# A change to a kernel

A Trainium2 kernel in raw Bass for eight cores. Each change is traced through the code before it is run; then its result is given, and at the end why.

## The inputs

From the reference program:

~~~python
D_MODEL = 1024
BATCH = 8
SEQ = 2048
DEPTH = 2
DEC_BATCH = 128
DEC_SEQ = 1
D_PLE = 256
EPS = 1e-6
CONV_W = 4
D_A = D_MODEL
A_BLOCKS = 8
A_BLK = D_A // A_BLOCKS
LRU_C = 8.0
D_B = D_MODEL
HD_B = 64
H_B = D_B // HD_B
N_B = 128
G_B = 2
CONV_DIM_B = D_B + 2 * G_B * N_B
CHUNK_B = 128
D_C = 2 * D_MODEL
H_C = 16
DK_C = 128
DV_C = D_C // H_C
HK_C = H_C * DK_C
CHUNK_C = 64
SUB_C = 16
N_AB = (DEPTH + 1) // 2
N_C = DEPTH // 2
IN_AB = 2 * D_A + D_B + CONV_DIM_B + H_B
IN_C = 2 * HK_C + 2 * D_C
F32 = jnp.float32
def setup_inputs(seed: int = 0) -> dict:
    key = jax.random.key(seed)
    ks = jax.random.split(key, 40)
    def nrm(k, shape, s):
        return s * jax.random.normal(k, shape, F32)
    a0 = jax.random.uniform(ks[15], (N_AB, D_A), F32, 0.9, 0.999)
    sa = a0 ** (1.0 / LRU_C)
    a_lam = jnp.log(sa) - jnp.log1p(-sa)
    dt0 = jnp.exp(jax.random.uniform(ks[18], (N_AB, H_B), F32, np.log(1e-3), np.log(0.1)))
    b_dt_bias = dt0 + jnp.log(-jnp.expm1(-dt0))
    b_a_log = jnp.log(jax.random.uniform(ks[19], (N_AB, H_B), F32, 1.0, 16.0))
    return {
        'x_prompt': nrm(ks[0], (BATCH, SEQ, D_MODEL), 1.0),
        'x_sample': nrm(ks[1], (DEC_BATCH, DEC_SEQ, D_MODEL), 1.0),
        'p_prompt': nrm(ks[2], (DEPTH, BATCH, SEQ, D_PLE), 1.0),
        'p_sample': nrm(ks[3], (DEPTH, DEC_BATCH, DEC_SEQ, D_PLE), 1.0),
        'state_a_h': nrm(ks[4], (N_AB, DEC_BATCH, D_A), 0.5),
        'state_a_conv': nrm(ks[5], (N_AB, DEC_BATCH, CONV_W - 1, D_A), 1.0),
        'state_b_ssm': nrm(ks[6], (N_AB, DEC_BATCH, H_B, HD_B, N_B), 0.3),
        'state_b_conv': nrm(ks[7], (N_AB, DEC_BATCH, CONV_W - 1, CONV_DIM_B), 1.0),
        'state_c': nrm(ks[8], (N_C, DEC_BATCH, H_C, DK_C, DV_C), 0.3),
        'norm_w': 1.0 + nrm(ks[9], (DEPTH, D_MODEL), 0.02),
        'norm_f': 1.0 + nrm(ks[10], (D_MODEL,), 0.02),
        'ab_w_in': nrm(ks[11], (N_AB, D_MODEL, IN_AB), D_MODEL ** -0.5),
        'a_conv_w': nrm(ks[12], (N_AB, CONV_W, D_A), 0.5),
        'a_conv_b': nrm(ks[13], (N_AB, D_A), 0.01),
        'a_w_r': nrm(ks[14], (N_AB, A_BLOCKS, A_BLK, A_BLK), A_BLK ** -0.5),
        'a_b_r': nrm(ks[16], (N_AB, D_A), 0.01),
        'a_w_i': nrm(ks[17], (N_AB, A_BLOCKS, A_BLK, A_BLK), A_BLK ** -0.5),
        'a_b_i': nrm(ks[20], (N_AB, D_A), 0.01),
        'a_lam': a_lam,
        'b_conv_w': nrm(ks[21], (N_AB, CONV_W, CONV_DIM_B), 0.5),
        'b_conv_b': nrm(ks[22], (N_AB, CONV_DIM_B), 0.01),
        'b_dt_bias': b_dt_bias,
        'b_a_log': b_a_log,
        'b_d': 1.0 + nrm(ks[23], (N_AB, H_B), 0.02),
        'b_norm_w': 1.0 + nrm(ks[24], (N_AB, D_B), 0.02),
        'ab_w_out': nrm(ks[25], (N_AB, D_A + D_B, D_MODEL), (D_A + D_B) ** -0.5),
        'c_w_in': nrm(ks[26], (N_C, D_MODEL, IN_C), D_MODEL ** -0.5),
        'c_lb': nrm(ks[27], (DEPTH, HK_C), 0.1),
        'c_norm_w': 1.0 + nrm(ks[28], (N_C, D_C), 0.02),
        'c_w_out': nrm(ks[29], (N_C, D_C, D_MODEL), D_C ** -0.5),
        'ple_proj': nrm(ks[30], (DEPTH, D_PLE, D_MODEL), D_PLE ** -0.5),
        'ple_gate': nrm(ks[31], (DEPTH, D_MODEL, D_MODEL), D_MODEL ** -0.5),
    }
~~~

## The kernel

This version passes the check below. Parts that the changes do not touch are left out, as marked.

~~~python
import numpy as np
import concourse.bass as bass
import concourse.mybir as mybir
from concourse.bass_utils import run_bass_kernel_spmd
from contextlib import ExitStack
F32, BF16 = mybir.dt.float32, mybir.dt.bfloat16
AF = mybir.ActivationFunctionType
ALU = mybir.AluOpType
AX = mybir.AxisListType
TH = 1024
NS = 16
NCOL = TH + NS
# ... lines 13 to 28 left out
    def wait_ge(self, sem, name, count):
        if count and self.passed.get(name, 0) < count:
            self.raw.wait_ge(sem, count)
            self.passed[name] = count
class Signal:
    def __init__(self, nc, es, counts, engine, name, step=1):
        self.sem = es.enter_context(nc.semaphore(name))
        self.counts, self.engine, self.name, self.step = counts, engine, name, step
        self.n = 0
    def up(self, *key):
        self.n += self.step
        self.counts.value[(self.name, *key)] = self.n
        self.engine.latest = (self.sem, self.name, self.n)
        return self.sem, self.step
    def at(self, *key):
        return self.sem, self.name, self.counts.look((self.name, *key))
    def close(self):
        self.counts.value[(self.name, "end")] = self.n
class Marks:
# ... lines 48 to 52 left out
    def at(self, *key):
        found = self.counts.value.get(("mark", *key))
        if found is None:
            return None, None, 0
        name, n = found
# ... lines 58 to 64 stand in the diff
        self.held = [None] * 8
    def space(self, first, width):
        pair = self.pairs[first // 2]
        return pair[:, :] if width == 2 else pair[:, 512 * (first % 2):512 * (first % 2) + 512]
    def take(self, *key, group="R"):
        firsts = self.SINGLES[group]
        first = firsts[self.n[group] % len(firsts)]
        self.n[group] += 1
        self.before, self.held[first] = (self.held[first], None), key
        self.counts.value[("bank", *key)] = (first, 1)
        return self.space(first, 1)
    def take_pair(self, group, *key):
        first = self.GROUPS[group][self.n[group] % len(self.GROUPS[group])]
        self.n[group] += 1
        self.before = tuple(self.held[first:first + 2])
# ... lines 80 to 82 left out
    def emptied(self, i=0):
        if self.before[i] is None:
            return None, None, 0
        return self.marks.at("emptied", *self.before[i])
    def of(self, *key):
        return self.space(*(self.counts.look(("bank", *key)) or (0, 2)))
    def empty(self, engine, *key):
        self.marks.put(engine, "emptied", *key)
# ... lines 91 to 95 left out
def weight_order():
    out = []
    for ps in range(2):
        out += [("a_x", 0, ps), ("b_x", 0, ps), ("a_g", 0, ps), ("b_bc", 0, ps), ("a_x", 1, ps), ("a_g", 1, ps), ("b_x", 1, ps)]
        out += [("ab_out", 0, ps), ("b_z", 0, ps), ("ab_out", 1, ps), ("b_z", 1, ps), ("ab_out", 2, ps), ("ab_out", 3, ps)]
        out += [("ple_g", 0, ps), ("ple_p", 0, ps), ("ple_g", 1, ps)]
        for p in range(8):
            if p == 5:
                out += [("c_out", 0, ps), ("c_out", 1, ps)]
            out += [("c_v", p, ps), ("c_g", p, ps), ("c_f", p, ps), ("c_q", p, ps)]
        out += [("c_out", 2, ps), ("c_out", 3, ps)]
        out += [("ple_g", 2, ps), ("ple_p", 1, ps), ("ple_g", 3, ps)]
    return out
def weight_source(D, name, i):
    if name in ("a_x", "a_g"):
        return D["ab_w_in"], 0, 8, (0 if name == "a_x" else 1024) + 512 * i, 512
    if name == "b_x":
        return D["ab_w_in"], 0, 8, 3072 + 512 * i, 512
    if name == "b_bc":
        return D["ab_w_in"], 0, 8, 4096, 512
    if name == "b_z":
        return D["ab_w_in"], 0, 8, 2048 + 512 * i, 512
    if name == "ab_out":
        return D["ab_w_out"], 1024 * (i // 2), 8, 512 * (i % 2), 512
    if name == "c_out":
        return D["c_w_out"], 1024 * (i // 2), 8, 512 * (i % 2), 512
    if name == "ple_g":
        return D["ple_gate"][i // 2], 0, 8, 512 * (i % 2), 512
    if name == "ple_p":
        return D["ple_proj"][i], 0, 2, 0, 1024
    col = {"c_q": 0, "c_f": 2048, "c_v": 4096, "c_g": 6144}[name]
    return D["c_w_in"], 0, 8, col + 256 * i, 256
HEAD = {"g": 0.0, "f": 0.22, "ln": 0.40, "q": 0.42, "fs": 0.34, "hk": 0.60, "hl": 0.62, "exp": 0.75, "hkv": 1.05, "A": 1.16, "hc": 1.20,
        "kv": 1.36, "S": 1.38, "ho": 1.50, "o": 1.74, "hn": 1.95, "fin": 2.05}
def head_order(ps):
# ... lines 131 to 134 left out
    for p in range(8):
        out += [(2 * p - 0.42, "v0", p), (2 * p + 0.58, "v1", p)]
    out += [(9.10 + 0.25 * c, "op", c) for c in range(8)]
# ... lines 138 to 152 stand in the diff
            slots = [ROUND[(at + k) % RING] for k in range(n)]
            at += n
        out.append((slots[0], sorted({held[k] for k in slots if held[k] >= 0})))
        for k in slots:
            held[k] = i
    return out
BLOCK_A = {"dg": -0.50, "x": 0.0, "cv": 0.60, "ri": 1.30, "ag": 1.34, "aa": 1.70, "sq": 1.90, "mix": 2.10}
CONV_B = {"bdg": -0.30, "bx": 0.0, "bcv": 0.80, "bs": 0.85}
def a_order(ps):
    out = [(c + at, st, c) for c in range(8) for st, at in BLOCK_A.items()]
    out += [(0.30 + 0.70 * k + at, st, k) for k in range(12) for st, at in CONV_B.items() if ps == 0 or st != "bs"]
    out += [(6.50, "dt", 0), (6.90, "da", 0)]
# ... lines 165 to 172 stand in the diff
        out += [(0.3, "zs", 0), (0.31, "zs", 1)]
# ... lines 174 to 181 stand in the diff
def seam_order(ps, layer):
    halves = (0, 1) if layer else (1,)
    out = []
# ... lines 185 to 190 left out
    for u in range(2):
        out += [(p0 + 8 * u + c, "pg", u, c) for c in range(8)] + [(p0 + 8 * u + c + 2.5, "sq", u, c) for c in range(8)]
# ... lines 193 to 227 left out
def write_program(counts):
    nc = bass.Bass("TRN2", target_bir_lowering=False)
    D = {k: nc.dram_tensor(k, list(v), F32, kind="ExternalInput").ap() for k, v in IN_SHAPES.items()}
    O = {k: nc.dram_tensor(k, list(v), F32, kind="ExternalOutput").ap() for k, v in OUT_SHAPES.items()}
    scr_bc = nc.dram_tensor("scr_bc", [4, 2048], F32, kind="Internal").ap()
    with ExitStack() as es:
# ... lines 234 to 236 left out
        def signal(engine, name, step=1):
            s = Signal(nc, es, counts, engine, name, step)
            sems[name] = s.sem
            signals.append(s)
            return s
# ... lines 242 to 246 left out
            def take(self, name, shape, dtype=F32):
                size = (2 if dtype == BF16 else 4) * int(np.prod(shape[1:]))
                t = nc.alloc_sbuf_tensor_at(name, list(shape), dtype, offset=self.at)
                self.at += -(-size // 32) * 32
                assert self.at <= nc.sbuf_usable_end, name
                return t
# ... lines 253 to 255 left out
        mle = keep.take("mle", [128, 128])
        mgt = keep.take("mgt", [128, 128])
        onesF = keep.take("onesF", [128, 128])
        identB = keep.take("identB", [128, 128], BF16)
# ... lines 260 to 322 left out
        xbcT = r.take("xbcT", [128, 12, TH], BF16)
# ... lines 324 to 329 left out
        Sb, Rm, Ee, cbm, xtm, btm, xdt, xdt2, ytmp, yy, ynb, ssq = ([] for _ in range(12))
# ... lines 331 to 404 left out
        yo = [r.take(f"yo{i}", [128, 1024]) for i in range(3)]
# ... lines 406 to 413 left out
        sq = r.take("sq", [128, 4, 512], BF16)
# ... lines 415 to 419 left out
        bank = Banks([es.enter_context(nc.psum_tensor(f"pb{i}", [128, 1024], F32)) for i in range(4)], marks, counts)
# ... lines 421 to 423 left out
        def weight_slots(key):
            _, _, kc, _, ncols = weight_source(D, key[0], key[1])
# ... lines 426 to 429 left out
        w_in = [signal(pool, f"w_in{i}", 16) for i in range(RING)]
        def weight(key):
            _, _, kc, _, ncols = weight_source(D, key[0], key[1])
# ... lines 433 to 451 left out
        hS_in = [signal(sp, f"hS_in{i}", 16) for i in range(2)]
        hS_out = [signal(sp, f"hS_out{i}", 16) for i in range(2)]
        y_out = [signal(sp, f"y_out{i}", 16) for i in range(3)]
        st_out = signal(sp, "st_out", 16)
        p_ini, p_x, p_nrm, p_y = (signal(pe, n) for n in ("p_ini", "p_x", "p_nrm", "p_y"))
        p_ax, p_cv, p_ri, p_ag = (signal(pe, n) for n in ("p_ax", "p_cv", "p_ri", "p_ag"))
        p_dt, p_bx, p_bcv, p_xt, p_dec, p_cb, p_seg = (signal(pe, n) for n in ("p_dt", "p_bx", "p_bcv", "p_xt", "p_dec", "p_cb", "p_seg"))
        p_yd, p_yo, p_S, p_z, p_yt = (signal(pe, n) for n in ("p_yd", "p_yo", "p_S", "p_z", "p_yt"))
        p_smp = signal(pe, "p_smp")
        p_out, p_pt, p_pg, p_pp = (signal(pe, n) for n in ("p_out", "p_pt", "p_pg", "p_pp"))
        p_v, p_f, p_q, p_g, p_A, p_kt, p_kv, p_o, p_hn = (
            signal(pe, n) for n in ("p_v", "p_f", "p_q", "p_g", "p_A", "p_kt", "p_kv", "p_o", "p_hn"))
        p_hs = signal(pe, "p_hs")
        p_fin = signal(pe, "p_fin")
        a_dv, a_x, a_sq, a_nrm = (signal(act, n) for n in ("a_dv", "a_x", "a_sq", "a_nrm"))
        a_ax, a_xc, a_ri, a_aa, a_sqrt, a_ag = (signal(act, n) for n in ("a_ax", "a_xc", "a_ri", "a_aa", "a_sqrt", "a_ag"))
        a_dt, a_bx, a_xbc, a_xt, a_dec, a_seg, a_Sb, a_z, a_sqz, a_rz, a_yt = (
            signal(act, n) for n in ("a_dt", "a_bx", "a_xbc", "a_xt", "a_dec", "a_seg", "a_Sb", "a_z", "a_sqz", "a_rz", "a_yt"))
        a_smp = signal(act, "a_smp")
        a_pt, a_hb, a_pg = (signal(act, n) for n in ("a_pt", "a_hb", "a_pg"))
        a_v, a_f, a_q, a_g, a_ln, a_sce, a_e1, a_em, a_kt, a_osq, a_hn, a_rs = (
            signal(act, n) for n in ("a_v", "a_f", "a_q", "a_g", "a_ln", "a_sce", "a_e1", "a_em", "a_kt", "a_osq", "a_hn", "a_rs"))
# ... lines 474 to 480 left out
        d_Rm, d_W, d_xdt, d_y1, d_S, d_yz, d_yn = (signal(dve, n) for n in ("d_Rm", "d_W", "d_xdt", "d_y1", "d_S", "d_yz", "d_yn"))
# ... lines 482 to 500 left out
        def samples_out(ps, name, half):
            return ps == (0 if (name, half) == ("ab_out", 0) else 1)
# ... lines 503 to 509 left out
        def half_of(layer):
            return ("ab_out", b_slot) if layer == 0 else ("c_out", lambda k: mix_slot(8 + k))
# ... lines 512 to 522 left out
        def tensor_program():
# ... lines 524 to 543 left out
            def square_sum(ps, w, u, c):
# ... lines 545 to 560 left out
                T.matmul(pb[:, :], lhsT=onesB[:], rhs=sq[:, c % 4, :], start=c == 0, stop=c == 7).then_inc(*p_nrm.up(ps, w, u, c))
# ... lines 562 to 601 left out
            def branch_a(ps):
                for st, c in a_order(ps):
                    s = c % 2
                    if st == "dt":
# ... lines 606 to 612 left out
                        i.then_inc(*p_dt.up(ps))
                    elif st == "dts":
# ... lines 615 to 619 left out
                        i.then_inc(*p_dt.up("s"))
                    elif st == "bx":
# ... lines 622 to 627 left out
                        proj_normed(pb, weight(key), fcol, ps, 0).then_inc(*p_bx.up(ps, c))
                        if ps == 0:
# ... lines 630 to 632 left out
                            proj(pb, weight(key), fcol, xnT, TH, NS).then_inc(*p_bx.up("s", c))
                        if c % 4 == 3:
                            marks.put(pe, "w_free", key)
                    elif st == "bcv":
# ... lines 637 to 644 left out
                        i.then_inc(*p_bcv.up(ps, c))
# ... lines 646 to 688 left out
            def out_block(ps, name, half, c, slots):
# ... lines 690 to 695 left out
                for t0 in (0, 512):
                    for k in range(8):
                        i = T.matmul(pb[:, t0:t0 + 512], lhsT=w[:, k, (c % 4) * 128:(c % 4) * 128 + 128], rhs=mixT[:, slots[k], t0:t0 + 512],
                                     start=k == 0, stop=k == 7)
                i.then_inc(*p_out.up(name, ps, half, c))
                if c % 4 == 3 and samples_out(ps, name, half):
# ... lines 702 to 704 left out
                    for c4 in range(4):
                        for k in range(8):
                            i = T.matmul(pb[:, 16 * c4:16 * c4 + 16], lhsT=w[:, k, c4 * 128:c4 * 128 + 128], rhs=mixT[:, slots[k], TH:TH + NS],
                                         start=k == 0, stop=k == 7)
                    i.then_inc(*p_out.up(name + "s", half, c))
                if c % 4 == 3:
                    marks.put(pe, "w_free", key)
# ... lines 712 to 718 stand in the diff
                            i = T.matmul(pb[:, 128 * k:128 * k + 128], lhsT=part[:], rhs=dta[:].rearrange("p j h -> p (j h)"), start=True, stop=True)
                        i.then_inc(*p_dec.up(ps))
                        continue
                    if st == "zs":
                        pe.wait_ge(*weight_here(("b_z", m, ps)))
# ... lines 724 to 726 left out
                        for i4 in range(4):
                            i = proj(pb[:, 16 * i4:16 * i4 + 16], weight(("b_z", m, ps)), 128 * i4, xnT, TH, NS)
                        i.then_inc(*p_z.up("s", m))
                        continue
                    if st == "op":
                        pe.wait_ge(*d_mix.at(ps, 7))
                        out_block(ps, "ab_out", 0, m, range(8))
# ... lines 734 to 739 left out
                        continue
                    if st in ("dI", "hq"):
                        continue
# ... lines 743 to 760 stand in the diff
                        pe.wait_ge(*bank.emptied(1))
                        pe.wait_ge(*d_Rm.at(ps, m))
                        for q in range(2):
                            i = T.matmul(pb[:, 512 * q:512 * q + 512], lhsT=mgtB[:], rhs=Rm[g][:, 4 * q:4 * q + 4, :].rearrange("p h t -> p (h t)"), start=True, stop=True)
                        i.then_inc(*p_seg.up(ps, m))
                    elif st == "z":
# ... lines 767 to 769 left out
                        for gg in range(2):
                            wz = weight(("b_z", gg, ps))
                            pe.wait_ge(*weight_here(("b_z", gg, ps)))
                            for kc in range(8):
                                i = T.matmul(pb[:, 512 * gg:512 * gg + 512], lhsT=xnT[:, kc, cs], rhs=wz[:, kc, :], start=kc == 0, stop=kc == 7)
                        i.then_inc(*p_z.up(ps, m))
                        if m == 14:
# ... lines 777 to 789 stand in the diff
                        for h in range(8):
                            hc = slice(h * 64, (h + 1) * 64)
                            T.matmul(pb[:, hc], lhsT=dI[:, 8 * g + h, :], rhs=xtm[g][:, hc], start=True, stop=False)
# ... lines 793 to 804 stand in the diff
                        for i4 in range(4):
                            i = T.transpose(pv[:, i4 * 128:(i4 + 1) * 128], ynb[g][:, i4 * 128:(i4 + 1) * 128], identB[:])
                        i.then_inc(*p_yt.up(ps, m))
                ended("pe", ("b", ps))
# ... lines 809 to 850 left out
            def seam(ps, layer):
                for st, u, c in seam_order(ps, layer):
# ... lines 853 to 856 left out
                    elif st == "pg":
                        key, pkey = ("ple_g", 2 * layer + c // 4, ps), ("ple_p", layer, ps)
# ... lines 859 to 931 left out
            def layer_c(ps):
                for st, h in head_order(ps):
# ... lines 934 to 944 left out
                    elif st == "sx":
# ... lines 946 to 948 left out
                        pe.wait_ge(*a_xbc.at("s", 11))
# ... lines 950 to 956 left out
                        pe.wait_ge(*d_smp.at("E"))
# ... lines 958 to 960 left out
                    elif st == "sf":
# ... lines 962 to 964 left out
                        pe.wait_ge(*d_smp.at("sq"))
# ... lines 966 to 1003 left out
                    elif st == "A":
# ... lines 1005 to 1008 left out
                        pv = pb[:, 0:512].bitcast(BF16)
# ... lines 1010 to 1016 left out
                        for j in range(NCH):
                            cs = slice(j * 128, (j + 1) * 128)
# ... lines 1019 to 1029 left out
                    elif st == "o":
# ... lines 1031 to 1035 left out
                        for j in range(NCH):
                            cs = slice(j * 128, (j + 1) * 128)
# ... lines 1038 to 1092 left out
        def scalar_program():
# ... lines 1094 to 1105 left out
            def x_block(ps, u, c):
                if c % 2 == 0:
                    act.wait_ge(*p_x.at(ps, u, c))
                    pb = bank.of("x", ps, u, c)
                    A.copy(out=hT[:, c, u * 512:(u + 1) * 512], in_=pb[:, :]).then_inc(*a_x.up(ps, u, c))
                    bank.empty(act, "x", ps, u, c)
            def square(ps, w, u, c):
                if w == 0:
                    act.wait_ge(*(a_x if c % 2 == 0 else d_x).at(ps, u, c))
# ... lines 1115 to 1168 left out
            def branch_a(ps):
                n = ncols_of(ps)
                for st, c in a_order(ps):
# ... lines 1172 to 1177 left out
                    elif st == "dts":
                        act.wait_ge(*p_dt.at("s"))
# ... lines 1180 to 1188 left out
                    elif st == "bx":
                        cidx = conv_block(c)[2]
                        act.wait_ge(*p_bx.at(ps, c))
                        if c > 1:
                            act.wait_ge(*p_bcv.at(ps, c - 2))
# ... lines 1194 to 1199 left out
                        if ps == 0:
                            act.wait_ge(*p_bx.at("s", c))
# ... lines 1202 to 1204 left out
                    elif st == "bcv":
                        act.wait_ge(*p_bcv.at(ps, c))
                        pb = bank.of("bcv", ps, c)
                        A.activation(out=xbcT[:, c, :], in_=pb, func=AF.Silu, bias=vcol("b_conv_b", conv_block(c)[2]), scale=1.0).then_inc(*a_xbc.up(ps, c))
                        bank.empty(act, "bcv", ps, c)
                    elif st == "bs":
                        act.wait_ge(*d_bcs.at(c))
                        A.activation(out=xbcsT[:, conv_block(c)[2], :], in_=bcs[s][:], func=AF.Silu).then_inc(*a_xbc.up("s", c))
# ... lines 1213 to 1249 left out
                    elif st == "ag":
                        act.wait_ge(*p_ag.at(ps, c))
                        act.wait_ge(*d_u.at(ps, c, 0))
                        pb = bank.of("a_g", ps, c)
                        A.activation(out=xc[s][:, 0:TH], in_=pb, func=AF.Silu).then_inc(*a_ag.up(ps, c))
                        bank.empty(act, "a_g", ps, c)
# ... lines 1256 to 1266 left out
                    elif st == "sq":
                        act.wait_ge(*d_aa.at(ps, c))
                        A.activation(out=rr[s][:, 0:n], in_=rr[s][:, 0:n], func=AF.Sqrt, scale=-0.25, bias=0.25).then_inc(*a_sqrt.up(ps, c))
            def branch_b(ps):
                for st, m in b_order(ps):
                    if st == "dec":
                        act.wait_ge(*p_dec.at(ps))
                        pb = bank.of("dec", ps)
                        A.activation(out=eall[:].rearrange("p a j h -> p (a j h)"), in_=pb[:, 0:384], func=AF.Exp).then_inc(*a_dec.up(ps))
                        bank.empty(act, "dec", ps)
# ... lines 1277 to 1290 left out
                    if st == "xt":
                        act.wait_ge(*p_xt.at(ps, m))
                        if m > 1:
                            act.wait_ge(*p_yd.at(ps, m - 2))
                        if j == 0:
                            A.copy(out=Sb[g][:], in_=Sssm[:, 512 * g:512 * (g + 1)]).then_inc(*a_Sb.up(ps, m))
                        pb = bank.of("xt", ps, m)
# ... lines 1298 to 1304 stand in the diff
                            act.wait_ge(*p_yd.at(ps, m - 2))
                        pb = bank.of("seg", ps, m)
                        A.activation(out=Ee[g][:].rearrange("p h t -> p (h t)"), in_=pb, func=AF.Exp).then_inc(*a_seg.up(ps, m))
                        bank.empty(act, "seg", ps, m)
# ... lines 1309 to 1315 left out
                    elif st == "sb" and j < NCH - 1:
# ... lines 1317 to 1319 left out
                    elif st == "sq":
# ... lines 1321 to 1326 left out
                    elif st == "yt":
                        act.wait_ge(*p_yt.at(ps, m))
                        pb = bank.of("yt", ps, m)
                        if m == 1:
                            act.wait_ge(*p_out.at("ab_out", ps, 0, 7))
# ... lines 1332 to 1335 left out
                        bank.empty(act, "yt", ps, m)
# ... lines 1337 to 1383 left out
            def layer_c(ps):
                n = ncols_late(ps)
                for st, h in head_order(ps):
# ... lines 1387 to 1396 left out
                    elif st == "g":
# ... lines 1398 to 1401 left out
                        A.activation(out=c_sgate[h % 3][:, 0:TH], in_=pb, func=AF.Silu).then_inc(*a_g.up(ps, h))
# ... lines 1403 to 1445 left out
                    elif st == "exp":
                        if ps == 1:
                            act.wait_ge(*a_ln.at(ps, h))
                            if h > 1:
                                act.wait_ge(*l_hs.at("S", h - 2, 1))
# ... lines 1451 to 1464 left out
                    elif st == "hc":
                        for u in range(2):
                            act.wait_ge(*d_hs.at("S", h, u))
# ... lines 1468 to 1516 left out
        def vector_program():
            V = nc.vector
            def setup():
                dve.wait_ge(*k_con.at("id"))
                V.tensor_copy(out=identB[:], in_=identF[:]).then_inc(*d_con.up("identB"))
# ... lines 1522 to 1591 left out
            def branch_a(ps):
                n = ncols_of(ps)
                sl = slice(TH, TH + NS)
                for st, c in a_order(ps):
                    s = c % 2
                    if st == "dt":
                        pb = bank.of("dt", ps)
                        dve.wait_ge(*p_dt.at(ps))
# ... lines 1600 to 1605 left out
                    elif st == "bdg":
                        cidx = conv_block(c)[2]
                        if c > 1:
                            dve.wait_ge(*p_bcv.at(ps, c - 2))
# ... lines 1610 to 1613 left out
                        for kk in range(4):
                            V.tensor_scalar(out=dgB[s][:, kk, :], in0=identB[:], scalar1=vcol("b_conv_w", kk * 12 + cidx), scalar2=None, op0=ALU.mult).then_inc(
                                *(d_bdg.up(ps, c) if kk == 3 else d_bdg.up(ps, c, kk)))
                    elif st == "bs":
                        cidx = conv_block(c)[2]
                        if c > 1:
                            dve.wait_ge(*a_xbc.at("s", c - 2))
# ... lines 1621 to 1627 left out
                    elif st == "dg":
# ... lines 1629 to 1634 left out
                        for kk in range(4):
                            V.tensor_scalar(out=dgA[s][:, kk, :], in0=identB[:], scalar1=vcol("a_conv_w", kk * 8 + c), scalar2=None, op0=ALU.mult).then_inc(
# ... lines 1637 to 1714 left out
            def branch_b(ps):
                for st, m in b_order(ps):
                    if st == "dI":
                        for h in range(16):
                            V.tensor_scalar(out=dI[:, h, :], in0=identB[:], scalar1=hb[:, 32 + h:33 + h], scalar2=None, op0=ALU.mult).then_inc(
                                *(d_con.up("dI", ps) if h == 15 else d_con.up("dI", ps, h)))
                        continue
                    if st == "op":
                        out_block(ps, "ab_out", 0, m)
# ... lines 1724 to 1732 left out
                    if st == "rm":
                        dve.wait_ge(*d_dt.at(ps, 1))
                        if m > 1:
                            dve.wait_ge(*p_seg.at(ps, m - 2))
                        V.tensor_tensor(out=Rm[g][:], in0=mle[:].unsqueeze(1).to_broadcast([128, 8, 128]),
# ... lines 1738 to 1746 stand in the diff
                    elif st == "xd":
                        dve.wait_ge(*a_xt.at(ps, m, 0))
                        dve.wait_ge(*a_dec.at(ps))
# ... lines 1750 to 1757 left out
                    elif st == "s2":
                        if m > 1:
                            dve.wait_ge(*a_sqz.at(ps, m - 2))
                        V.tensor_tensor(out=ytmp[g][:].rearrange("p (h q) -> p h q", q=64), in0=Sg.rearrange("p (h q) -> p h q", q=64),
                                        in1=eall[:, 2, j, hs].unsqueeze(2).to_broadcast([128, 8, 64]), op=ALU.mult).then_inc(*d_S.up(ps, m, "dec"))
                        dve.wait_ge(*d_S.at(ps, m, "dec"))
                        dve.wait_ge(*a_Sb.at(ps, m))
                        dve.wait_ge(*p_S.at(ps, m))
                        pb = bank.of("S", ps, m)
                        V.tensor_tensor(out=Sg, in0=ytmp[g][:], in1=pb, op=ALU.add).then_inc(*d_S.up(ps, m))
                        bank.empty(dve, "S", ps, m)
                    elif st == "y1":
                        dve.wait_ge(*p_yo.at(ps, m))
                        dve.wait_ge(*d_S.at(ps, m))
                        pb = bank.of("yo", ps, m)
                        V.tensor_tensor(out=ytmp[g][:].rearrange("p (h q) -> p h q", q=64), in0=pb.rearrange("p (h q) -> p h q", q=64),
                                        in1=eall[:, 0, j, hs].unsqueeze(2).to_broadcast([128, 8, 64]), op=ALU.mult).then_inc(*d_y1.up(ps, m, 0))
                        bank.empty(dve, "yo", ps, m)
                        dve.wait_ge(*d_y1.at(ps, m, 0))
                        pb = bank.of("yd", ps, m)
                        V.tensor_tensor(out=yy[g][:], in0=ytmp[g][:], in1=pb, op=ALU.add).then_inc(*d_y1.up(ps, m, 1))
                        bank.empty(dve, "yd", ps, m)
                    elif st == "yz":
# ... lines 1781 to 1783 left out
                    elif st == "yn":
# ... lines 1785 to 1790 left out
            def seam(ps, layer):
                if (ps, layer) == (1, 1):
                    V.tensor_copy(out=hl3[:, :, 0], in_=hlast[:, :]).then_inc(*d_fin.up("hl3"))
                for st, u, c in seam_order(ps, layer):
# ... lines 1795 to 1819 left out
                    elif st == "y":
# ... lines 1821 to 1830 left out
                        V.scalar_tensor_tensor(out=yo[j % 3][:], in0=pb, scalar=rsy[:, j:j + 1], in1=wnf[:], op0=ALU.mult, op1=ALU.mult).then_inc(*d_y.up(ps, j))
                        bank.empty(dve, "y", ps, j)
                    elif st == "ys":
# ... lines 1834 to 1837 left out
                        V.scalar_tensor_tensor(out=yo[2][0:16, :], in0=pb[0:16, :], scalar=rsS[:, 0:1], in1=wnf[0:16, :], op0=ALU.mult, op1=ALU.mult).then_inc(*d_y.up(ps, "s"))
# ... lines 1839 to 1854 left out
            def layer_c(ps):
# ... lines 1856 to 1861 left out
                for st, h in head_order(ps):
                    s = h % 2
                    B3 = c_B[s][:].rearrange("p (j t) -> p j t", t=128)
                    if st == "se":
                        V.tensor_copy(out=s_E[:].rearrange("p (h q) -> p h q", q=64), in_=identF[0:16, 0:16].unsqueeze(2).to_broadcast([16, 16, 64])).then_inc(*d_smp.up("E"))
# ... lines 1867 to 1877 left out
                    elif st == "sr":
                        g, q, c = unit(h)
                        dve.wait_ge(*l_smp.at(h, "SC"))
                        V.tensor_reduce(out=s_yT[:, c, 4 * q:4 * q + 4], in_=s_SC[:], axis=AX.X, op=ALU.add).then_inc(*d_smp.up("y", h))
                    elif st == "sf":
# ... lines 1883 to 1889 left out
                        V.tensor_tensor(out=s_yT[:], in0=s_yT[:], in1=szT[:], op=ALU.mult).then_inc(*d_smp.up("yz"))
                        dve.wait_ge(*d_smp.at("yz"))
                        V.tensor_tensor(out=s_ysq[:], in0=s_yT[:], in1=s_yT[:], op=ALU.mult).then_inc(*d_smp.up("sq"))
                    elif st == "sg":
                        bn = VCOL["b_norm_w"]
                        dve.wait_ge(*a_smp.at("rs"))
                        for g in range(2):
                            V.tensor_tensor(out=s_yT[:, 4 * g:4 * g + 4, :], in0=s_yT[:, 4 * g:4 * g + 4, :],
                                            in1=s_rs[:, 16 * g:16 * g + 16].unsqueeze(1).to_broadcast([128, 4, NS]), op=ALU.mult).then_inc(*d_smp.up("yn", g))
                        for g in range(2):
                            dve.wait_ge(*d_smp.at("yn", g))
# ... lines 1901 to 1951 left out
                    elif st == "hkv":
                        for u in range(2):
                            dve.wait_ge(*l_hs.at("S", h, u))
                            dve.wait_ge(*p_hs.at("kv", h, u))
                            pb = bank.of("hkv", h, u)
                            V.tensor_tensor(out=hs_S[:, 8 * u:8 * u + 8, :], in0=hs_S[:, 8 * u:8 * u + 8, :], in1=pb.rearrange("p (b v) -> p b v", v=128),
                                            op=ALU.add).then_inc(*d_hs.up("S", h, u))
# ... lines 1959 to 1980 left out
                    elif st == "fin":
# ... lines 1982 to 1985 left out
                        if h == 12:
                            dve.wait_ge(*p_out.at("c_out", ps, 0, 7))
# ... lines 1988 to 2018 left out
        def pool_program():
# ... lines 2020 to 2023 left out
            G.affine_select(out=mle[:], in_=onesF[:], pattern=[[1, 128]], compare_op=ALU.is_ge, fill=0.0, base=0, channel_multiplier=-1).then_inc(*k_con.up("le"))
            G.affine_select(out=mgt[:], in_=onesF[:], pattern=[[-1, 128]], compare_op=ALU.is_gt, fill=0.0, base=0, channel_multiplier=1).then_inc(*k_con.up("gt"))
            G.dma_start(out=wr[:], in_=D["a_w_r"].rearrange("k c d -> c k d")).then_inc(*wg_in.up(0))
            G.dma_start(out=wi[:], in_=D["a_w_i"].rearrange("k c d -> c k d")).then_inc(*wg_in.up(1))
            G.dma_start(out=wdt[:], in_=D["ab_w_in"].rearrange("(k p) f -> p k f", p=128)[:, :, 4608:4624]).then_inc(*wg_in.up("end"))
# ... lines 2029 to 2041 left out
            for st, h in head_order(0):
                if st == "su":
                    g, q, c = unit(h)
                    S = s_S[h % 2]
                    pool.wait_ge(*d_smp.at("xdt"))
                    pool.wait_ge(*sS_in[h % 2].at(h))
                    G.tensor_tensor(out=S[:], in0=S[:], in1=s_dx[:, c, 16 + 4 * q:20 + 4 * q].unsqueeze(2).to_broadcast([128, 4, 128]), op=ALU.mult).then_inc(*l_smp.up(h, "dec"))
# ... lines 2049 to 2052 left out
                    G.tensor_tensor(out=S[:], in0=S[:], in1=s_xB[:], op=ALU.add).then_inc(*l_smp.up(h, "S"))
                    if h > 0:
                        pool.wait_ge(*d_smp.at("y", h - 1))
                    pool.wait_ge(*l_smp.at(h, "S"))
                    G.tensor_tensor(out=s_SC[:], in0=S[:], in1=s_Cb[:].rearrange("p (b n) -> p b n", n=128), op=ALU.mult).then_inc(*l_smp.up(h, "SC"))
# ... lines 2058 to 2063 left out
            for st, h in head_order(1):
                if st == "hl":
# ... lines 2066 to 2072 left out
                    for u in range(2):
                        pool.wait_ge(*hS_in[u].at(h))
                        G.tensor_tensor(out=hs_S[:, 8 * u:8 * u + 8, :], in0=hs_S[:, 8 * u:8 * u + 8, :],
                                        in1=hs_eg[h % 2][:, 8 * u:8 * u + 8].unsqueeze(2).to_broadcast([128, 8, 128]), op=ALU.mult).then_inc(*l_hs.up("S", h, u))
# ... lines 2077 to 2081 left out
        def sync_program():
            Q = nc.sync
            def setup():
# ... lines 2085 to 2093 left out
                for i, name in enumerate(("b_dt_bias", "b_a_log", "b_d")):
                    Q.dma_start(out=hb[:, 16 * i:16 * i + 16], in_=D[name].rearrange("(o h) -> o h", o=1).partition_broadcast(128)).then_inc(*hb_in.up(i))
                for i, name in enumerate(("b_dt_bias", "b_a_log", "b_d")):
                    Q.dma_start(out=hbT[:, i:i + 1], in_=D[name].rearrange("(h o) -> h o", o=1)).then_inc(*hb_in.up("T", i))
                hb_in.close()
            def states():
                Q.dma_start(out=ss1[:], in_=D["sac"].rearrange("b k f -> b (k f)")).then_inc(*ss_in.up(0))
                Q.dma_start(out=ss2[:], in_=D["sbc"].rearrange("b k f -> b (k f)")).then_inc(*ss_in.up(1))
                Q.dma_start(out=ss3[:], in_=D["sah"][:, :]).then_inc(*ss_in.up("end"))
                Q.dma_start(out=O["acs"][:, 0:2, :], in_=D["sac"][:, 1:3, :]).then_inc(*st_out.up("acs"))
                Q.dma_start(out=O["bcs"][:, 0:2, :], in_=D["sbc"][:, 1:3, :]).then_inc(*st_out.up("bcs"))
            def load_x(ps):
                for g in range(2):
                    r0 = ps * TH + g * 512
                    Q.dma_start(out=xin[g][:], in_=D["xp"][r0:r0 + 512, :].rearrange("(j p) f -> p j f", p=128)).then_inc(*x_in[g].up(ps))
            def load_p(ps, layer):
                r0 = ps * TH
                Q.dma_start(out=pin[layer][:], in_=D["pp"][layer, r0:r0 + TH, :].rearrange("(j p) f -> p j f", p=128)).then_inc(*p_in.up(ps, layer))
            def ssd_load(n):
# ... lines 2113 to 2124 left out
                Q.dma_start(out=s_S[n % 2][:], in_=D["sbs"][4 * q:4 * q + 4, 2 * c:2 * c + 2, :, :].rearrange("b h q n -> (h q) b n")).then_inc(*sS_in[n % 2].up(n))
            def ssd_samples():
# ... lines 2127 to 2129 left out
                for n in range(32):
# ... lines 2131 to 2133 left out
                    sp.wait_ge(*l_smp.at(n, "S"))
                    Q.dma_start(out=O["bss"][4 * q:4 * q + 4, 2 * c:2 * c + 2, :, :].rearrange("b h q n -> (h q) b n"), in_=s_S[n % 2][:]).then_inc(*sS_out[n % 2].up(n))
            def layer_c(ps):
# ... lines 2137 to 2140 left out
                if ps == 1:
                    for h in range(16):
                        for u in range(2):
# ... lines 2144 to 2146 left out
                            Q.dma_start(out=hs_S[:, 8 * u:8 * u + 8, :], in_=D["sc"][8 * u:8 * u + 8, h, :, :].rearrange("b k v -> k b v")).then_inc(*hS_in[u].up(h))
# ... lines 2148 to 2151 left out
                        for u in range(2):
                            sp.wait_ge(*d_hs.at("S", h, u))
                            Q.dma_start(out=O["cs"][8 * u:8 * u + 8, h, :, :].rearrange("b k v -> k b v"), in_=hs_S[:, 8 * u:8 * u + 8, :]).then_inc(*hS_out[u].up(h))
            def store(ps):
                for j in range(NCH):
                    r0 = ps * TH + j * 128
                    sp.wait_ge(*d_y.at(ps, j))
                    Q.dma_start(out=O["y_p"][r0:r0 + 128, :], in_=yo[j % 3][:]).then_inc(*y_out[j % 3].up(ps, j))
# ... lines 2160 to 2166 left out
            def last():
                sp.wait_ge(*d_y.at(1, "s"))
                Q.dma_start(out=O["y_s"][:, :], in_=yo[2][0:16, :]).then_inc(*y_out[2].up(1, "s"))
# ... lines 2170 to 2177 left out
            Q.dma_start(out=xsn[:], in_=D["xs"][:, :]).then_inc(*xs_in.up(0))
# ... lines 2179 to 2181 left out
            for ps in range(2):
                enter(sp, ("a", ps))
                Q.dma_start(out=wbn[:], in_=D["b_norm_w"].rearrange("(o h) -> o h", o=1).partition_broadcast(128)).then_inc(*wn_in.up(ps))
                load_p(ps, 0)
                enter(sp, ("b", ps))
                if ps == 1:
                    Q.dma_start(out=psn[:], in_=D["psm"][0]).then_inc(*ps_in.up(0))
                layer_c(ps)
                enter(sp, ("c", ps))
                Q.dma_start(out=wnf[:], in_=D["norm_f"].rearrange("(o h) -> o h", o=1).partition_broadcast(128)).then_inc(*wf_in.up(ps))
                if ps == 0:
                    load_x(1)
                else:
                    Q.dma_start(out=psn[:], in_=D["psm"][1]).then_inc(*ps_in.up(1))
# ... lines 2196 to 2213 left out
IN_SHAPES = {
# ... lines 2215 to 2230 left out
    I = {k: np.asarray(v) for k, v in inputs.items()}
# ... lines 2232 to 2270 left out
~~~

## The check

Each version is built for the chip and then run in the instruction-level simulator with its race detector on. The run must end, and the outputs must be finite and agree with the reference within bounds. A version can fail by a data race, a semaphore race, a deadlock, NaN or inf, wrong values, a read of memory that it has not written, or a refusal by the build. The simulator fills memory that was never written with NaN and refuses most reads of bytes that still belong to an earlier tile. The race detector takes semaphore waits and drains, with what follows from them, as order. Queue order serves between TensorE's matmuls and transposes, except in the row-tile case below; on another engine it does not order a compute instruction's write after an earlier compute instruction's read, whatever the distance. It also counts as data races, when nothing orders them, two engines on one PSUM bank and 32-partition quadrant, reads included; two matmuls from different row tiles of one tiling mode into one bank and quadrant; and two Pool instructions in which different Q7 cores both read or both write the same 16 partitions, the cores being counted from each operand's start partition. A wait on an engine's compute instruction covers its earlier compute instructions. Most reads of SBUF or PSUM bytes last written under another tensor's name are refused, padding included.

## Change 1, to the kernel above

~~~diff
--- before.py
+++ after.py
@@ -58,7 +58,7 @@
         return self.sems[name], name, n
 class Banks:
     GROUPS = {"P": (0, 2), "A": (4,), "O": (6,), "Q": (0, 2, 4, 6), "Y": (0, 2, 4)}
-    SINGLES = {"S": (4, 5, 6, 7), "R": (0, 1, 2, 3, 4, 5), "N": (6, 7)}
+    SINGLES = {"D": (4,), "E": (5,), "X": (6,), "T": (7,), "R": (0, 1, 2, 3, 4, 5), "N": (6, 7)}
     def __init__(self, pairs, marks, counts):
         self.pairs, self.marks, self.counts = pairs, marks, counts
         self.n = {name: 0 for name in (*self.SINGLES, *self.GROUPS)}
@@ -138,15 +138,17 @@
     out += [(15.80, "pt", 0), (15.90, "pt", 1)]
     return [(st, i) for _, st, i in sorted(out)]
 RING = 8
-FIXED = {("a_x", 0): 0, ("a_g", 0): 2, ("b_x", 0): 6, ("b_bc", 0): 4, ("a_x", 1): 0, ("a_g", 1): 2, ("b_x", 1): 6, ("ab_out", 0): 4, ("b_z", 0): 0,
-         ("ab_out", 1): 2, ("b_z", 1): 6, ("ab_out", 2): 4, ("ab_out", 3): 2, ("ple_g", 0): 0, ("ple_p", 0): 6, ("ple_g", 1): 4}
-ROUND = (7, 2, 3, 0, 1, 6, 4, 5)
+FIXED = {("a_x", 0): 6, ("b_x", 0): 0, ("a_g", 0): 2, ("b_bc", 0): 4, ("a_x", 1): 6, ("a_g", 1): 2, ("b_x", 1): 0, ("ab_out", 0): 4, ("b_z", 0): 6,
+         ("ab_out", 1): 2, ("b_z", 1): 0, ("ab_out", 2): 4, ("ab_out", 3): 2, ("ple_g", 0): 6, ("ple_p", 0): 0, ("ple_g", 1): 4,
+         ("c_out", 2): 4, ("c_out", 3): 6, ("ple_g", 2): 0, ("ple_p", 1): 2, ("ple_g", 3): 4}
+ROUND = (1, 2, 3, 0, 6, 7, 4, 5)
 def weight_ring(order, size):
     at, held, out = 0, [-1] * RING, []
     for i, key in enumerate(order):
         n = size(key)
         if key[:2] in FIXED:
-            at, slots = 0, [FIXED[key[:2]] + k for k in range(n)]
+            slots = [FIXED[key[:2]] + k for k in range(n)]
+            at += -at % RING if key[0] != "c_out" else n
         else:
             while [ROUND[(at + k) % RING] - ROUND[at % RING] for k in range(n)] != list(range(n)):
                 at += 1
@@ -165,8 +167,8 @@
     if ps == 0:
         out.append((6.55, "dts", 0))
     return [(st, i) for _, st, i in sorted(out)]
-CHUNK_B = {"rm": -1.60, "xt": -1.55, "cb": -0.80, "seg": -1.20, "xd": -1.00, "w": -0.60, "S": -0.50, "yd": 0.20, "yo": 0.25, "s2": 0.10, "sb": 0.60, "y1": 0.70, "yz": 0.80,
-           "sq": 0.90, "yn": 1.50, "yt": 1.80}
+CHUNK_B = {"rm": -1.60, "xt": -1.50, "seg": -1.20, "xd": -1.00, "w": -0.60, "S": -0.45, "yd": 0.20, "yo": 0.25, "s2": 0.10, "sb": 0.60, "y1": 0.70, "yz": 0.80,
+           "sq": 0.90, "yn": 1.50, "yt": 2.15}
 def b_order(ps):
     out = [(-2.0, "dec", 0), (-0.9, "dI", 0)]
     if ps == 0:
@@ -174,8 +176,8 @@
     for m in range(16):
         out += [(m + at, st, m) for st, at in CHUNK_B.items()]
         if m % 2 == 0:
-            out.append((m + 0.1, "z", m))
-    out += [(-1.90 + 0.45 * c, "op", c) for c in range(8)]
+            out.append((m + 0.1 if m else -1.90, "z", m))
+    out += [(-1.55 + 0.40 * c, "op", c) for c in range(8)]
     out += [(10.0 + 1.20 * c, "oq", c) for c in range(4)] + [(11.0 + 1.20 * c, "hq", c) for c in range(4)]
     out += [(13.0, "pt", 0), (13.3, "pt", 1)]
     return [(st, i) for _, st, i in sorted(out)]
@@ -712,7 +714,7 @@
             def branch_b(ps):
                 for st, m in b_order(ps):
                     if st == "dec":
-                        pb = bank.take("dec", ps, group="S")
+                        pb = bank.take("dec", ps, group="D")
                         pe.wait_ge(*bank.emptied())
                         pe.wait_ge(*d_dt.at(ps, 1))
                         for k, part in enumerate((mle, mgt, onesF)):
@@ -743,18 +745,14 @@
                     j, g = divmod(m, 2)
                     cs = slice(j * 128, (j + 1) * 128)
                     if st == "xt":
-                        pb = bank.take("xt", ps, m, group="S")
+                        pb = bank.take("xt", ps, m, group="X")
                         pe.wait_ge(*bank.emptied())
                         pe.wait_ge(*a_xbc.at(ps, 11 if g else 7))
                         pv = pb.bitcast(BF16)
                         for i5, k in enumerate((8 * g, 8 * g + 1, 8 * g + 2, 8 * g + 3, 4 + 2 * g)):
                             i = T.transpose(pv[:, i5 * 128:(i5 + 1) * 128], xbcT[:, k, cs], identB[:])
                         i.then_inc(*p_xt.up(ps, m))
-                    elif st == "cb":
-                        pb = bank.take("cb", ps, m, group="S")
-                        pe.wait_ge(*bank.emptied())
-                        pe.wait_ge(*a_xbc.at(ps, 7))
-                        T.matmul(pb[:, 0:128], lhsT=xbcT[:, 4 + 2 * g, cs], rhs=xbcT[:, 5 + 2 * g, cs], start=True, stop=True).then_inc(*p_cb.up(ps, m))
+                        T.matmul(pb[:, 320:448], lhsT=xbcT[:, 4 + 2 * g, cs], rhs=xbcT[:, 5 + 2 * g, cs], start=True, stop=True).then_inc(*p_cb.up(ps, m))
                     elif st == "seg":
                         pb = bank.take_pair("P", "seg", ps, m)
                         pe.wait_ge(*bank.emptied(0))
@@ -777,13 +775,13 @@
                             for gg in range(2):
                                 marks.put(pe, "w_free", ("b_z", gg, ps))
                     elif st == "S":
-                        pb = bank.take("S", ps, m, group="S")
+                        pb = bank.take("S", ps, m, group="T")
                         pe.wait_ge(*bank.emptied())
                         pe.wait_ge(*a_xt.at(ps, m, 1))
                         pe.wait_ge(*d_xdt.at(ps, m, 2))
                         T.matmul(pb, lhsT=btm[g][:], rhs=xdt2[g][:], start=True, stop=True).then_inc(*p_S.up(ps, m))
                     elif st == "yd":
-                        pb = bank.take("yd", ps, m, group="S")
+                        pb = bank.take("yd", ps, m, group="D")
                         pe.wait_ge(*bank.emptied())
                         pe.wait_ge(*d_con.at("dI", ps))
                         pe.wait_ge(*d_W.at(ps, m))
@@ -793,12 +791,12 @@
                             i = T.matmul(pb[:, hc], lhsT=Ee[g][:, h, :], rhs=xdt[g][:, hc], start=False, stop=True)
                         i.then_inc(*p_yd.up(ps, m))
                     elif st == "yo":
-                        pb = bank.take("yo", ps, m, group="S")
+                        pb = bank.take("yo", ps, m, group="E")
                         pe.wait_ge(*bank.emptied())
                         pe.wait_ge(*a_Sb.at(ps, m))
                         T.matmul(pb, lhsT=xbcT[:, 5 + 2 * g, cs], rhs=Sb[g][:], start=True, stop=True).then_inc(*p_yo.up(ps, m))
                     elif st == "yt":
-                        pb = bank.take("yt", ps, m, group="S")
+                        pb = bank.take("yt", ps, m, group="T")
                         pe.wait_ge(*bank.emptied())
                         pe.wait_ge(*d_yn.at(ps, m))
                         pv = pb.bitcast(BF16)
@@ -1298,7 +1296,6 @@
                         pv = pb.bitcast(BF16)
                         A.copy(out=xtm[g][:], in_=pv[:, 0:512]).then_inc(*a_xt.up(ps, m, 0))
                         A.copy(out=btm[g][:], in_=pv[:, 512:640]).then_inc(*a_xt.up(ps, m, 1))
-                        bank.empty(act, "xt", ps, m)
                     elif st == "seg":
                         act.wait_ge(*p_seg.at(ps, m))
                         if m > 1:
@@ -1738,9 +1735,10 @@
                                         in1=dta[:, j, hs].unsqueeze(2).to_broadcast([128, 8, 128]), op=ALU.mult).then_inc(*d_Rm.up(ps, m))
                     elif st == "w":
                         dve.wait_ge(*p_cb.at(ps, m))
-                        pb = bank.of("cb", ps, m)
-                        V.tensor_tensor(out=cbm[g][:], in0=pb[:, 0:128], in1=mle[:], op=ALU.mult).then_inc(*d_W.up(ps, m, "cb"))
-                        bank.empty(dve, "cb", ps, m)
+                        dve.wait_ge(*a_xt.at(ps, m, 1))
+                        pb = bank.of("xt", ps, m)
+                        V.tensor_tensor(out=cbm[g][:], in0=pb[:, 320:448], in1=mle[:], op=ALU.mult).then_inc(*d_W.up(ps, m, "cb"))
+                        bank.empty(dve, "xt", ps, m)
                         dve.wait_ge(*d_W.at(ps, m, "cb"))
                         dve.wait_ge(*a_seg.at(ps, m))
                         V.tensor_tensor(out=Ee[g][:], in0=Ee[g][:], in1=cbm[g][:].unsqueeze(1).to_broadcast([128, 8, 128]), op=ALU.mult).then_inc(*d_W.up(ps, m))
~~~

### Trace

1. The diff, in order.
 - `Banks.SINGLES`: rotating group S over banks 4 to 7 becomes D (4), E (5), X (6), T (7). R, N and the pairs stay.
 - `FIXED`, `ROUND`, `weight_ring`: new weight slots. `at` is rounded up rather than zeroed, and `c_out` 2 and 3 become fixed.
 - `CHUNK_B`: `cb` is dropped; `xt` moves from -1.55 to -1.50, `S` from -0.50 to -0.45, `yt` from 1.80 to 2.15.
 - `b_order`: `z` of m = 0 moves to -1.90; `op` starts at -1.55 with step 0.40.
 - Tensor `dec` and `yd` use D; `xt` uses X and now contains the `cb` matmul into columns 320:448; `S` and `yt` use T; `yo` uses E.
 - Scalar `xt`: `bank.empty(act, "xt", ps, m)` is removed.
 - Vector `w`: adds a wait on `a_xt(ps, m, 1)`, reads `pb[:, 320:448]` of the xt bank, and marks that bank empty.

2. Weight ring, first part. A 512-column source with kc 8 has 4096 elements per partition and a 256-column one has 2048; the `FIXED` starts, two apart, fit two slots and one. `b_z` 0 takes 6,7 after `a_x` 1; `ab_out` 1 takes 2,3 after `a_g` 1; `b_z` 1 takes 0,1 after `b_x` 1; `ab_out` 0 takes 4,5 after `b_bc`. Can the earlier `z` at -1.90 wait for a weight that cannot arrive? The four previous holders are all consumed in `branch_a`, so none needs a later branch_b entry. `ab_out` 2 follows `ab_out` 0, freed after `op` 3 at -0.35. `ple_g` 0 follows `b_z` 0, freed at m = 14. No cycle appears.

3. Weight ring, layer c. Counting from a multiple of 8, p = 0 to 4 use 20 single slots. `c_out` 0 is then at index 4: ROUND 6,7 are consecutive. `c_out` 1 gets 4,5. p = 5 gets 1,2,3,0; p = 6 gets 6,7,4,5; p = 7 gets 1,2,3,0. Fixed `c_out` 2 at 4,5 and `c_out` 3 at 6,7 replace p = 6's slots and add 4 to `at` (36 to 40). `ple_g` 2 takes 0,1, `ple_p` 1 takes 2, and `ple_g` 3 takes 4,5 behind `c_out` 2. `c_out` 0's last `op` use is c = 3 at 9.85, before the `v0` of p = 6 at 11.58. Held lists still come from `held[k]`, so each load names the previous keys. The order closes.

4. Bank order for D and E. D holds `dec` at -2.0, then `yd` m at m+0.20. `dec` is emptied by Scalar. `yd` m is emptied in `y1` at m+0.70, before `yd` m+1 at m+1.20. E holds `yo` at m+0.25, also emptied in `y1`. Each wait points to `branch_a` or to an earlier entry of the sorted order that every engine's branch_b shares, so no cycle follows.

5. T holds `S` at m-0.45 and `yt` at m+2.15. First trips: S0 -0.45, S1 0.55, S2 1.55, yt0 2.15, S3 2.55, yt1 3.15. S0 is emptied by `s2` at 0.10. yt0 waits for S2's emptying at 2.10, and S3 waits for yt0's, which Scalar does at its own 2.15 entry. Middle: yt6 at 8.15 follows S8 at 7.55, emptied at 8.10. Last: yt15 at 17.15 follows yt14 at 16.15. For `ynb[g]`, the next writer is `yn` m+2 at m+3.50, after `yt` m. The Scalar `yt` of m = 1 waits for `op` 7, now at 1.25, before 3.15. All of this is consistent.

6. X holds only `xt` at m-1.50. Vector empties it at `w`, m-0.60; the next take is `xt` m+1 at m-0.50. For m = 0, 7 and 15 the relevant empties are: none; `w` 6 at 5.40 before `xt` 7 at 5.50; `w` 14 at 13.40 before `xt` 15 at 13.50. The Vector mark comes after its `dve.wait_ge(*a_xt.at(ps, m, 1))`, so the removed Scalar mark is covered for the next tensor write. That closes reuse of the bank.

7. Column overlap inside X. Five bf16 transposes write 640 two-byte elements, which is 320 fp32 columns, 0:320. The matmul writes 320:448. The bytes are disjoint and within 512. The matmul's `start=True` clears written-bits over the bank but not data, as the Trainium skill's PSUM page states, so the transposed data remain. The operands `xbcT[:, 4 + 2 * g]` and `5 + 2 * g` are blocks 4,5 or 6,7. The wait `a_xbc.at(ps, 11 if g else 7)` covers them, since 11 is later than 7 on one counting semaphore.

8. Two engines on bank 6. Tensor issues:
 `i.then_inc(*p_xt.up(ps, m))` on the last transpose, and then `T.matmul(pb[:, 320:448], ...).then_inc(*p_cb.up(ps, m))`.
 Scalar does `act.wait_ge(*p_xt.at(ps, m))`, then `A.copy(out=xtm[g][:], in_=pv[:, 0:512])` and `A.copy(out=btm[g][:], in_=pv[:, 512:640])`. Is the matmul ordered against those reads? For m = 0, ps = 0, the value Scalar awaits is `p_xt` = 1, raised when the fifth transpose completes. The matmul comes after that increment and raises only `p_cb`. Scalar's printed `xt` block has waits on `p_xt`, on `p_yd(m - 2)` for m > 1, and an `Sb` copy when j = 0; none is on `p_cb`, and `p_yd(m - 2)` concerns an older instruction. Tensor has no wait between the last transpose and the matmul, so it does not wait for Scalar's copies either.

9. Could something indirect order them? The Vector waits, `p_cb` and the new `a_xt(ps, m, 1)`, put Vector's read after both parties, but do not order the parties against each other. A wait on a Tensor instruction covers earlier ones, not the later matmul. Thus the matmul writes all 128 partitions (M = 128) of bank 6 while Scalar may read the same bank and quadrants. Disjoint columns do not help: the Trainium skill's PSUM page says a different address in the same bank and quadrant still collides, and the check counts the pair as a data race. The Scalar copy can begin when the last transpose ends, just when the matmul runs. Before the change `cb` had its own take from a rotating group, so consecutive takes fell in different banks.

10. Same pair at a middle trip, m = 7: the wait is `p_xt` of m = 7 against the matmul of m = 7, with the same gap. At m = 15 likewise. The fault recurs 16 times per pass and is independent of timing in the order the semaphores give.

11. Remaining: the moved `z` of m = 0 reads `xnT` and both `b_z` weights behind `weight_here`; its bank wait is left out. The Vector `w` operands take one PSUM input and one SBUF input, which is legal. No further fault appears in the printed lines.

12. Weighing: slots, bank reuse, written-bits and operands close, and no cycle was found. The unordered Tensor matmul and Scalar copies on bank 6 in step 8 stand on every schedule, and the first occurrence is m = 0 of the first pass. The forecast is a reported data race, a PSUM bank conflict between Tensor and Scalar.

Verdict before the run: it fails with a data race (chance of passing: 4 in 100).

### Result

The version failed with a data race.

~~~text
PsumBankConflict: PSUM bank conflict (core 0): Activation READ(pb3) and the earlier PE WRITE(pb3) both use PSUM bank 6, partitions 0-31, and nothing orders them: the earlier instruction is PE instruction #1159 and engine Activation is only synchronized with PE instructions through #1158.
Prior Instruction I-1576 :  PE Matmult out=[dt.float32@pb3_set+320:[[1024, 128], [1, 128]]] in=[dt.bfloat16@xbcT_111_set+5120:[[12288, 128], [1, 128]], dt.bfloat16@xbcT_111_set+4096:[[12288, 128], [1, 128]]] start_tensor_calc=True stop_tensor_calc=True tile_size=(128, 128) tile_position=(0, 0)  update:S[p_cb]++1
Current Instruction I-12954 : ACT TensorCopy out=[dt.bfloat16@xtm0_120_set:[[512, 128], [1, 512]]] in=[dt.bfloat16@pb3_set:[[2048, 128], [1, 512]]]  update:S[a_xt]++1
~~~

## Trying a fix

Step 8 found this fault: instruction #1159 is the matmul at `pb3_set+320` that raises `p_cb`, and Activation, synchronized only through #1158, makes the `xtm0` copy from bank 6. Scalar must wait for `p_cb`, which already exists and also covers the earlier transposes.

~~~diff
--- before.py
+++ after.py
@@ -1288,5 +1288,5 @@
                     j, g = divmod(m, 2)
                     if st == "xt":
-                        act.wait_ge(*p_xt.at(ps, m))
+                        act.wait_ge(*p_cb.at(ps, m))
                         if m > 1:
                             act.wait_ge(*p_yd.at(ps, m - 2))
~~~

Both Scalar copies now follow the matmul, and through it the five transposes. Vector already waits for the second copy before reading bank 6, and its mark guards the next take. No cycle arises, because the matmul directly follows the transposes and has no wait of its own. The increments of `p_xt` lose their printed waiter, which should be harmless. The remaining risk is a second fault in the moved `z`, the weight slots or left-out lines. Chance of passing: 85 in 100.

The patched version passed the check.

The run confirms that with the `p_cb` wait the check is clean and that no further fault shows; the patched version was not run on a chip. The patch cures the fault and gives up only the overlap of Scalar's copies with this matmul, which the shared bank forbids. "Scalar must wait for `p_cb`" is too strong: raising `p_xt` on the matmul would supply the same order.

## Why change 1 failed

PSUM is guarded by bank and 32-partition quadrant, not by bytes: the check's stated rule counts two engines there as a race, disjoint columns or not. Before the change `cb` took its own bank and waited for `bank.emptied()`, so Scalar's wait on the last transpose was enough.

A chip is exposed too: the Trainium skill's PSUM page gives TensorE writes against ScalarE reads in one bank and quadrant, disjoint columns included, as `PSUM_COLLISION` with status 1004 and wrong reads. This kernel on a chip: not run.

The trace in hindsight. The forecast was right, and steps 8 and 9 decided it. Step 10's recurrence at other m and step 12's "first pass" are consistent with the message, which shows one pair at m = 0 and prints no pass. Recounted and found to hold: 640 two-byte elements are 320 columns, `op` 7 stands at 1.25, and `c_out` 2 and 3 take `at` from 36 to 40. One detail of step 6 is loose and does not touch the verdict: it gives no emptying for m = 0, but `take` looks up `self.held[first]` by bank, so `xt` 0 looks up bank 6's previous holder. Step 11 rested on a left-out bank wait for `z`. The patched version keeps the ring, the T bank and the removed Scalar mark, and it passes, which settles the doubts of steps 2 to 7 for this check.

To carry over. When a matmul is added to a PSUM bank that another engine reads, check that the matmul and the reads are ordered one way or the other, even when the columns are disjoint. Either the count that the reader waits for is raised by that matmul or by something ordered after it, or the matmul waits until the reads are done.
